# A change to a kernel

A Trainium2 kernel in Tile. Each change is traced through the code before it is run; then its result is given, and at the end why.

## The inputs

From the reference program:

~~~python
D_MODEL = 1024
BATCH = 1
SEQ = 512
DEPTH = 2
GRID_W = 64
CTX_LEN = 256
HEAD_DIM = 64
N_Q_HEADS = 8
N_KV_HEADS = 2
Q_PER_KV = N_Q_HEADS // N_KV_HEADS
ATTN_WIDTH = N_Q_HEADS * HEAD_DIM
KV_WIDTH = N_KV_HEADS * HEAD_DIM
WINDOW = 128
BLOCK = 128
ROPE_BASE = 10000.0
POOL_WINDOWS = (2, 4, 8, 16)
POOL_GROUP = 64
POOL_WIDTH = POOL_GROUP * len(POOL_WINDOWS)
CONV_WIDTH = 256
CONV_K = 31
N_BRANCH = 3
SPLIT_POOL = POOL_WIDTH
SPLIT_Q = SPLIT_POOL + ATTN_WIDTH
SPLIT_K = SPLIT_Q + KV_WIDTH
SPLIT_V = SPLIT_K + KV_WIDTH
SPLIT_CONV = SPLIT_V + 2 * CONV_WIDTH
IN_WIDTH = SPLIT_CONV + N_BRANCH * D_MODEL
D_FF = 4 * D_MODEL
ALPHA = (2 * DEPTH) ** 0.25
BETA = (8 * DEPTH) ** -0.25
LN_EPS = 1e-5
NEG = -1e30
kernel_name = "hybrid_pool_swa_conformer_deepnorm_dit"
_drawn_inputs = setup_inputs
def setup_inputs(seed: int = 0) -> dict:
    key = jax.random.key(seed)
    ks = jax.random.split(key, 32)
    f = jnp.float32
    D = D_MODEL
    def nrm(k, shape, s):
        return jax.random.normal(k, shape, f) * s
    return {
        "x": nrm(ks[0], (BATCH, SEQ, D), 1.0),
        "c": nrm(ks[1], (BATCH, D), 1.0),
        "ctx": nrm(ks[2], (BATCH, CTX_LEN, D), 1.0),
        "c_ctx": nrm(ks[3], (D,), 1.0),
        "w_mod": nrm(ks[4], (DEPTH, D, 6 * D), 0.5 * D ** -0.5),
        "b_mod": nrm(ks[5], (DEPTH, 6 * D), 0.02),
        "w_in": nrm(ks[6], (DEPTH, D, IN_WIDTH), D ** -0.5),
        "b_in": nrm(ks[7], (DEPTH, IN_WIDTH), 0.02),
        "pool_w": nrm(ks[8], (DEPTH, len(POOL_WINDOWS), POOL_GROUP, POOL_GROUP), POOL_GROUP ** -0.5),
        "pool_scale": 1.0 + nrm(ks[9], (DEPTH, POOL_WIDTH), 0.02),
        "w_pool_out": nrm(ks[10], (DEPTH, POOL_WIDTH, D), POOL_WIDTH ** -0.5),
        "attn_sink": nrm(ks[11], (DEPTH, N_Q_HEADS), 0.5),
        "w_attn_out": nrm(ks[12], (DEPTH, ATTN_WIDTH, D), ATTN_WIDTH ** -0.5),
        "conv_w": nrm(ks[13], (DEPTH, CONV_K, CONV_WIDTH), CONV_K ** -0.5),
        "conv_b": nrm(ks[14], (DEPTH, CONV_WIDTH), 0.02),
        "conv_ln_g": 1.0 + nrm(ks[15], (DEPTH, CONV_WIDTH), 0.02),
        "conv_ln_b": nrm(ks[16], (DEPTH, CONV_WIDTH), 0.02),
        "w_conv_out": nrm(ks[17], (DEPTH, CONV_WIDTH, D), CONV_WIDTH ** -0.5),
        "w_out": nrm(ks[18], (DEPTH, D, D), BETA * D ** -0.5),
        "ln1_g": 1.0 + nrm(ks[19], (DEPTH, D), 0.02),
        "ln1_b": nrm(ks[20], (DEPTH, D), 0.02),
        "w_mlp1": nrm(ks[21], (DEPTH, D, D_FF), D ** -0.5),
        "b_mlp1": nrm(ks[22], (DEPTH, D_FF), 0.02),
        "w_mlp2": nrm(ks[23], (DEPTH, D_FF, D), BETA * D_FF ** -0.5),
        "b_mlp2": nrm(ks[24], (DEPTH, D), 0.02),
        "ln2_g": 1.0 + nrm(ks[25], (DEPTH, D), 0.02),
        "ln2_b": nrm(ks[26], (DEPTH, D), 0.02),
    }
def setup_inputs(seed=0):
    import zlib
    import numpy as np
    out = dict(_drawn_inputs(seed))
    spreads = {}
    factors = {'ctx': 8.0,
     'c_ctx': 4.197,
     'b_mod': 3.352,
     'b_in': 8.0,
     'pool_scale': 8.0,
     'attn_sink': 8.0,
     'w_attn_out': 2.76,
     'conv_b': 8.0,
     'conv_ln_g': 8.0,
     'conv_ln_b': 8.0,
     'b_mlp1': 8.0,
     'b_mlp2': 8.0}
    for name, (base, spread) in spreads.items():
        noise = np.random.default_rng([zlib.crc32(name.encode()), seed]).standard_normal(out[name].shape)
        drawn = base * np.exp(spread * noise) if base else spread * noise
        out[name] = __import__('jax').numpy.asarray(drawn.astype(out[name].dtype))
    for name, factor in factors.items():
        out[name] = (out[name] * factor).astype(out[name].dtype)
    return out
~~~

## The kernel

This version passes the check below. Parts that the changes do not touch are left out, as marked.

~~~python
import math
from contextlib import ExitStack
import numpy as np
import concourse.bass as bass
import concourse.tile as tile
from concourse import mybir
from concourse._compat import with_exitstack
F32 = mybir.dt.float32
F32R = mybir.dt.float32r
AF = mybir.ActivationFunctionType
ALU = mybir.AluOpType
AX = mybir.AxisListType
PSUM = bass.MemoryType.PSUM
DRAM = bass.MemoryType.DRAM
P = 128
D = 1024
KD = D // P
TL, TC = 512, 256
TA = TL + TC
DEPTH = 2
NH, NKV, HD = 8, 2, 64
SCALE = HD ** -0.5
ALPHA = (2 * DEPTH) ** 0.25
EPS = 1e-5
NEG = -1e30
CK = 31
HALO = CK // 2
PADP = 8
RW = TL + 2 * HALO
RB = 6
NIN = 36
NF = 32
GRP = 4
NGRP = NF // GRP
NRING = 6
NEXTRA = 4
T_POOL, T_Q, T_K, T_V, T_A, T_B, T_G = 0, 2, 6, 7, 8, 10, 12
POOL_W = (2, 4, 8, 16)
SHUF = [(i + 16) % 32 for i in range(32)]
@with_exitstack
def backbone(ctx: ExitStack, tc: tile.TileContext, I: dict, out: bass.AP):
    nc = tc.nc
    V, S, G, T = nc.vector, nc.scalar, nc.gpsimd, nc.tensor
    cst = ctx.enter_context(tc.tile_pool(name="cst", bufs=1))
    ab = ctx.enter_context(tc.tile_pool(name="ab", bufs=1))
    dram = ctx.enter_context(tc.tile_pool(name="dram", bufs=1, space=DRAM))
    psa = ctx.enter_context(tc.tile_pool(name="psa", bufs=4, space=PSUM))
    cnt = {"n": 0}
    def uid(s):
        cnt["n"] += 1
        return f"{s}_{cnt['n']}"
    def bank(pool=None):
        return (pool or psa).tile([P, 512], F32, tag="ps", name=uid("ps"))
    def load(pool, ap, tag, **kw):
        t = pool.tile(list(ap.shape), F32, tag=tag, name=uid(tag), **kw)
        nc.sync.dma_start(out=t, in_=ap)
        return t
    ident = load(cst, I["ident"], "ident")
    idr = cst.tile([P, P], F32R, tag="idr", name="idr")
    V.tensor_copy(idr, ident)
    mhalf = cst.tile([P, 8], F32, tag="mhalf", name="mhalf")
    V.memset(mhalf, -0.5)
    sc = cst.tile([P, KD, 32], F32, tag="sc", name="sc")
    AB = [
        [ab.tile([P, KD, TA], F32R, tag=f"{n}{h}", name=f"act{n}{h}") for h in "hl"]
        for n in "ab"
    ]
    wp = ctx.enter_context(tc.tile_pool(name="wp", bufs=NRING))
    ring = {"n": 0, "lo": 0, "extra": None}
    def raw():
        return wp.tile([P, 512], F32, tag="raw", name=uid("raw"), bufs=6)
    def weight_unit(ap):
        r = raw()
        nc.sync.dma_start(out=r, in_=ap)
        n = NRING + (NEXTRA if ring["extra"] else 0)
        pool = wp if ring["n"] % n < NRING else ring["extra"]
        ring["n"] += 1
        wh = pool.tile([P, 512], F32R, tag="wh", name=uid("wh"))
        wl = pool.tile([P, 512], F32R, tag="wl", name=uid("wl"))
        S.copy(wh, r)
        ring["lo"] += 1
        e = V if ring["lo"] % 3 == 0 else G
        e.tensor_tensor(out=wl, in0=r, in1=wh[:].bitcast(F32), op=ALU.subtract)
        return wh, wl
    def weight_a(ap):
        u = [weight_unit(ap[:, c:c + 512]) for c in range(0, ap.shape[1], 512)]
        def at(hl, k):
            return u[k // 4][hl][:, (k % 4) * P:(k % 4 + 1) * P]
        return at
    def mm_a(w, x, ks, outs, w0=0):
        for n, k in enumerate(ks):
            first, last = n == 0, n == len(ks) - 1
            for hl, xs in ((0, (0, 1)), (1, (0,))):
                for xi in xs:
                    for ps, sl in outs:
                        T.matmul(ps, w(hl, w0 + n), x[xi][:, k, sl],
                                 start=(first and hl == 0 and xi == 0),
                                 stop=(last and hl == 1))
    def mm_b(ps, x, k0, n, tsl, w):
        for k in range(n):
            wh, wl = w[k]
            T.matmul(ps, x[0][:, k0 + k, tsl], wh, start=(k == 0), stop=False)
            T.matmul(ps, x[0][:, k0 + k, tsl], wl, start=False, stop=False)
            T.matmul(ps, x[1][:, k0 + k, tsl], wh, start=False, stop=(k == n - 1))
    modT = {}
    grow = {}
    def mod_steps(i, s, pool):
        ps = bank(pool)
# ... lines 109 to 121 left out
        if s in (2, 5):
            d = dram.tile([2, D], F32, tag=f"g{i}{s}", name=uid("gd"))
# ... lines 124 to 126 left out
        else:
            for h in range(2):
                T.transpose(ps[:, 256 + h * P:256 + (h + 1) * P], row[:, h * P:(h + 1) * P], ident)
            m = cst.tile([P, 2, 4, 2], F32, tag=f"mT{i % 2}{s}", name=uid("mT"))
# ... lines 131 to 137 left out
    def mod_section(i, s, pool=None):
        for _ in mod_steps(i, s, pool):
            pass
    LS, CS = slice(0, TL), slice(TL, TA)
    def split(hi, lo, src, eh, el):
        if eh is S:
            S.copy(hi, src)
        else:
            eh.tensor_copy(hi, src)
        el.tensor_tensor(out=lo, in0=src, in1=hi.bitcast(F32), op=ALU.subtract)
    def stats(pool, n):
        return pool.tile([P, n, 6], F32, tag="st", name=uid("st"), bufs=6)
    def ln_finish(pool, st):
        mv = pool.tile([P, 2], F32, tag="mv", name=uid("mv"), bufs=6)
        V.bn_aggr(mv, st)
        rs = pool.tile([P, 3], F32, tag="rs", name=uid("rs"), bufs=6)
        V.tensor_scalar(out=rs[:, 0:1], in0=mv[:, 1:2], scalar1=EPS, scalar2=None, op0=ALU.add)
        G.tensor_tensor(out=rs[:, 1:2], in0=rs[:, 0:1], in1=mhalf[:, 0:1], op=ALU.pow)
        V.scalar_tensor_tensor(out=rs[:, 2:3], in0=mv[:, 0:1], scalar=-1.0, in1=rs[:, 1:2],
                               op0=ALU.mult, op1=ALU.mult)
        return mv[:, 0:1], rs[:, 1:2], rs[:, 2:3]
    def normalise(pool, xt, nt):
        st = stats(pool, 2)
        for h in range(2):
            V.bn_stats(st[:, h, :], xt[:, h * 512:(h + 1) * 512])
        mu, rs, nmr = ln_finish(pool, st)
        V.tensor_scalar(out=nt[:, 0:512], in0=xt[:, 0:512], scalar1=mu, scalar2=rs,
                        op0=ALU.subtract, op1=ALU.mult)
        S.activation(nt[:, 512:1024], xt[:, 512:1024], AF.Identity, bias=nmr, scale=rs)
    def modulate(pool, nt, i, s, st, dst, tt):
        sh, scl = modT[i, s][:, st, :], modT[i, s + 1][:, st, :]
        for h in range(2):
            ps = bank()
            for k in range(4):
                kk = 4 * h + k
                T.transpose(ps[:, k * P:(k + 1) * P], nt[:, kk * P:(kk + 1) * P], ident)
            hf = pool.tile([P, 4, P], F32, tag="hf", name=uid("hf"), bufs=2)
            for k in range(4):
                kk = 4 * h + k
                src = ps[:, k * P:(k + 1) * P]
                if k % 2 == 0:
                    V.tensor_scalar(out=hf[:, k, :], in0=src, scalar1=scl[:, kk:kk + 1],
                                    scalar2=sh[:, kk:kk + 1], op0=ALU.mult, op1=ALU.add)
                else:
                    S.activation(hf[:, k, :], src, AF.Identity, bias=sh[:, kk:kk + 1],
                                 scale=scl[:, kk:kk + 1])
            sl = (slice(None), slice(4 * h, 4 * h + 4), slice(tt * P, (tt + 1) * P))
            split(dst[0][sl], dst[1][sl], hf[:, :, :], S, G)
    def conv_branch(pool, i, j, cvec, ps_a, ps_b, b_in, st, dst):
        n = TL if st == 0 else TC
        sg = pool.tile([P, RW], F32, tag="t", name=uid("sgb"), bufs=RB)
        S.activation(sg[:, :n], ps_b, AF.Sigmoid, bias=b_in[:, T_B + j:T_B + j + 1])
        gl = pool.tile([P, RW], F32, tag="t", name=uid("gl"), bufs=RB)[:, :n + 2 * HALO]
        G.memset(gl[:, 0:HALO], 0.0)
        G.memset(gl[:, HALO + n:], 0.0)
        V.scalar_tensor_tensor(out=gl[:, HALO:HALO + n], in0=ps_a,
                               scalar=b_in[:, T_A + j:T_A + j + 1], in1=sg[:, :n],
                               op0=ALU.add, op1=ALU.mult)
        acc = pool.tile([P, n], F32, tag=f"ca{st}", name=uid("ca"), bufs=2)
        V.tensor_scalar(out=acc, in0=gl[:, 0:n], scalar1=cvec[:, j, 0:1], scalar2=cvec[:, j, 31:32],
                        op0=ALU.mult, op1=ALU.add)
        for k in range(1, CK):
            V.scalar_tensor_tensor(out=acc, in0=gl[:, k:k + n], scalar=cvec[:, j, k:k + 1],
                                   in1=acc, op0=ALU.mult, op1=ALU.add)
        return acc
    def conv_norm(pool, cvec, accs, st, dst):
        n = TL if st == 0 else TC
        base = 0 if st == 0 else TL
        for b0 in range(0, n, 256):
            pts = [bank() for _ in range(2)]
            for q in range(2):
                c0 = b0 + q * P
                pt = bank()
                for j in range(2):
                    T.transpose(pt[:, j * P:(j + 1) * P], accs[j][:, c0:c0 + P], ident)
                sb = stats(pool, 1)
                V.bn_stats(sb[:, 0, :], pt[:, 0:256])
                mu, rs, _ = ln_finish(pool, sb)
                nt = pool.tile([P, RW], F32, tag="t", name=uid("cn"), bufs=RB)[:, :256]
                V.tensor_scalar(out=nt, in0=pt[:, 0:256], scalar1=mu, scalar2=rs,
                                op0=ALU.subtract, op1=ALU.mult)
                for j in range(2):
                    T.transpose(pts[j][:, q * P:(q + 1) * P], nt[:, j * P:(j + 1) * P], ident)
            for j in range(2):
                g, b = cvec[:, j, 32:33], cvec[:, j, 33:34]
                y = pool.tile([P, RW], F32, tag="t", name=uid("cy"), bufs=RB)[:, :256]
                V.tensor_scalar(out=y, in0=pts[j][:, 0:256], scalar1=g, scalar2=b,
                                op0=ALU.mult, op1=ALU.add)
                sg = pool.tile([P, RW], F32, tag="t", name=uid("cs"), bufs=RB)[:, :256]
                S.activation(sg, y, AF.Sigmoid)
                V.tensor_mul(y, y, sg)
                sl = (slice(None), 2 + j, slice(base + b0, base + b0 + 256))
                split(dst[0][sl], dst[1][sl], y[:, :], S, G)
    def pool_branch(pool, j, ps, b_in, inv, st, dst):
        n = TL if st == 0 else TC
        base = 0 if st == 0 else TL
        w = n + 2 * PADP
        up = pool.tile([P, RW], F32, tag="t", name=uid("up"), bufs=RB)[:, :w]
        G.memset(up[:, 0:PADP], 0.0)
        G.memset(up[:, PADP + n:], 0.0)
        S.activation(up[:, PADP:PADP + n], ps, AF.Identity, bias=b_in[:, T_POOL + j:T_POOL + j + 1])
        prev, lvl = up, 0
        s = {}
        for lvl in range(1, 2 * j + 3):
            o = 1 << (lvl - 1)
            t = pool.tile([P, RW], F32, tag="t", name=uid("pw"), bufs=RB)[:, :w]
            r0 = 64 if lvl == 2 * j + 2 else 0
            lo = o // 2
            hi_ = o - lo if o == 1 else lo
            if o == 1:
                a, b = prev[r0:, 0:w - 1], prev[r0:, 1:w]
                G.tensor_tensor(out=t[r0:, 1:w], in0=a, in1=b, op=ALU.add)
                valid = (1, w)
            else:
                v0, v1 = valid
                a, b = prev[r0:, v0:v1 - 2 * lo], prev[r0:, v0 + 2 * lo:v1]
                G.tensor_tensor(out=t[r0:, v0 + lo:v1 - lo], in0=a, in1=b, op=ALU.add)
                valid = (v0 + lo, v1 - lo)
            s[lvl] = t
            prev = t
        d = pool.tile([P, RW], F32, tag="t", name=uid("pd"), bufs=RB)[:, :n]
        for h in range(2):
            lvl = 2 * j + 1 + h
            r = slice(64 * h, 64 * h + 64)
            t = s[lvl]
            V.scalar_tensor_tensor(out=d[r, :], in0=t[r, PADP:PADP + n], scalar=1.0 / (1 << lvl),
                                   in1=up[r, PADP:PADP + n], op0=ALU.mult, op1=ALU.subtract)
            for e, c in ((0, 0), (1, n - 8)):
                V.tensor_mul(d[r, c:c + 8], t[r, PADP + c:PADP + c + 8], inv[r, j, e * 8:e * 8 + 8])
                V.tensor_sub(d[r, c:c + 8], d[r, c:c + 8], up[r, PADP + c:PADP + c + 8])
        sl = (slice(None), 4 + j, slice(base, base + n))
        split(dst[0][sl], dst[1][sl], d[:, :], S, G)
    def rope(pool, qf, cs):
        sh = pool.tile([P, TL], F32, tag="rs1", name=uid("rsh"), bufs=1)
        V.stream_shuffle(out=sh, in_=qf[:, LS], mask=SHUF)
        G.tensor_tensor(out=sh, in0=sh, in1=cs[:, 1, :], op=ALU.mult)
        V.tensor_mul(qf[:, LS], qf[:, LS], cs[:, 0, :])
        V.tensor_add(qf[:, LS], qf[:, LS], sh)
    def softmax_pv(pool, pp, g, heads, Pt, nk, vtiles, negm, sums, V_, sink, dst, qsl):
        es = pp.tile([P, 4], F32, tag="es", name=uid("es"), bufs=2)
# ... lines 278 to 284 left out
        for n, vt in enumerate(vtiles):
# ... lines 286 to 288 left out
            ph = pp.tile([P, 512], F32R, tag="pth", name=uid("pth"), bufs=2)
            pl = pp.tile([P, 512], F32R, tag="ptl", name=uid("ptl"), bufs=2)
# ... lines 291 to 295 left out
        t1 = pp.tile([64, 4, P], F32, tag="t1", name=uid("t1"), bufs=1)
        S.copy(t1, po[64:128, :].rearrange("p (a q) -> p a q", a=4))
        ot = pp.tile([P, 2, P], F32, tag="ot", name=uid("ot"), bufs=2)
# ... lines 299 to 301 left out
        sl = (slice(None), slice(4 + 2 * g, 6 + 2 * g), qsl)
        split(dst[0][sl], dst[1][sl], ot[:, :, :], S, V)
    def attn_ctx(pool, pp, pss, g, nb, Q, KH, KL, V_, nsink, sink, dst):
        qsl = slice(TL + nb * P, TL + (nb + 1) * P)
        s = pss.tile([P, 1024], F32, tag="S", name=uid("S"))
        for a in range(4):
            o = s[:, a * 256:(a + 1) * 256]
            T.matmul(o, Q[a][:, qsl], KH[g][:, CS], start=True, stop=False)
            T.matmul(o, Q[a][:, qsl], KL[g][:, CS], start=False, stop=True)
        negm = pp.tile([P, 4], F32, tag="ngm", name=uid("ngm"), bufs=2)
        mx = pp.tile([P, 4], F32, tag="mx", name=uid("mx"), bufs=2)
        V.tensor_reduce(out=mx, in_=s.rearrange("p (a k) -> p a k", a=4), axis=AX.X, op=ALU.max)
        V.scalar_tensor_tensor(out=negm, in0=mx, scalar=-SCALE, in1=nsink[:, 4 * g:4 * g + 4],
                               op0=ALU.mult, op1=ALU.min)
        sums = pp.tile([P, 4], F32, tag="sums", name=uid("sums"), bufs=2)
        Pt = []
        for a in range(4):
            p = pp.tile([P, 640], F32, tag="P", name=uid("P"), bufs=4)
            S.activation(p[:, :256], s[:, a * 256:(a + 1) * 256], AF.Exp, bias=negm[:, a:a + 1],
                         scale=SCALE, accum_out=sums[:, a:a + 1])
            Pt.append(p[:, :256])
        softmax_pv(pool, pp, g, None, Pt, 256, [4, 5], negm, sums, V_, sink, dst, qsl)
    def attn_lat(pool, pp, pss, g, n, Q, KH, KL, V_, nsink, sink, dst, masks):
# ... lines 325 to 329 left out
        negm = pp.tile([P, 4], F32, tag="ngm", name=uid("ngm"), bufs=2)
        mx = pp.tile([P, 4], F32, tag="mx", name=uid("mx"), bufs=2)
        sums = pp.tile([P, 4], F32, tag="sums", name=uid("sums"), bufs=2)
        Pt = []
        for a in range(4):
            s = pss.tile([P, 1024], F32, tag="S", name=uid("S"))
# ... lines 336 to 348 left out
            V.scalar_tensor_tensor(out=negm[:, a:a + 1], in0=mx[:, a:a + 1], scalar=-SCALE,
                                   in1=nsink[:, 4 * g + a:4 * g + a + 1], op0=ALU.mult, op1=ALU.min)
            p = pp.tile([P, 640], F32, tag="P", name=uid("P"), bufs=4)
            S.activation(p[:, :nk], o, AF.Exp, bias=negm[:, a:a + 1], scale=SCALE,
                         accum_out=sums[:, a:a + 1])
            Pt.append(p[:, :nk])
        softmax_pv(pool, pp, g, None, Pt, nk, list(range(t0, t1 + 1)) + [4, 5], negm, sums, V_, sink,
                   dst, qsl)
    def w_phase(i, A, B, has_ctx, fill):
        outs_all = [(0, LS), (1, CS)] if has_ctx else [(0, LS)]
        W = TA if has_ctx else TL
        with ExitStack() as ph:
            sm = ph.enter_context(tc.tile_pool(name=f"smW{i}", bufs=1, reuse_waits="tile"))
            b_in = load(sm, I["b_in"][i], "b_in")
            cvec = load(sm, I["cvec"][i], "cvec")
            inv = load(sm, I["inv"], "inv")
            psc = load(sm, I["psc"][i], "psc")
            sink = load(sm, I["sink"][i], "sink")
            nsink = sm.tile([P, NH], F32, tag="nsink", name=uid("nsink"))
            V.tensor_scalar(out=nsink, in0=sink, scalar1=-1.0, scalar2=None, op0=ALU.mult)
            bg = sm.tile([P, 3 * KD], F32, tag="bg", name=uid("bg"))
            V.tensor_scalar(out=bg, in0=b_in[:, T_G:], scalar1=0.5, scalar2=None, op0=ALU.mult)
            mg = ph.enter_context(tc.tile_pool(name=f"mg{i}", bufs=3, reuse_waits="tile"))
            sgd = [dram.tile([P, W], F32, tag=f"sg{i}{m}", name=uid("sgd")) for m in range(KD)]
            mfd = [dram.tile([P, W], F32, tag=f"mf{i}{m}", name=uid("mfd")) for m in range(KD)]
            def proj(t, both):
                w = weight_a(I["win"][i, t])
                o = [(bank()[:, :TL], LS)]
                if both:
                    o.append((bank()[:, :TC], CS))
                mm_a(w, A, range(KD), o)
                return [x[0] for x in o]
            def gate(m, b):
                t = KD * b + m
                g = mg.tile([P, W], F32, tag="sg", name=uid("sg"))
                for ps, sl in zip(proj(T_G + t, has_ctx), (LS, CS)):
                    S.activation(g[:, sl], ps, AF.Tanh, bias=bg[:, t:t + 1], scale=0.5)
                return g
            def branch(w, ks, w0, g):
                o = [(bank()[:, :sl.stop - sl.start], sl) for _, sl in outs_all]
                mm_a(w, B, ks, o, w0)
                for ps, sl in o:
                    V.scalar_tensor_tensor(out=g[:, sl], in0=g[:, sl], scalar=1.0, in1=ps,
                                           op0=ALU.add, op1=ALU.mult)
            with ExitStack() as mix:
                kv = mix.enter_context(tc.tile_pool(name=f"kv{i}", bufs=1, reuse_waits="tile"))
                pss = mix.enter_context(tc.tile_pool(name=f"pss{i}", bufs=2, space=PSUM, reuse_waits="tile"))
                cs = load(kv, I["cs"], "cs")
                masks = kv.tile([P, 2, P], F32R, tag="masks", name=uid("masks"))
                KH = [kv.tile([P, TA], F32R, tag=f"kh{g}", name=uid("kh")) for g in range(NKV)]
                KL = [kv.tile([P, TA], F32R, tag=f"kl{g}", name=uid("kl")) for g in range(NKV)]
                V_ = kv.tile([P, 6, NKV, P], F32R, tag="V", name=uid("V"))
                def evac(ps, t):
                    qf = kv.tile([P, TA], F32, tag="qf", name=uid("qf"))
                    for st, p_ in enumerate(ps):
                        sl = (LS, CS)[st]
                        S.activation(qf[:, sl], p_, AF.Identity, bias=b_in[:, t:t + 1])
                    return qf
                def queries(g):
                    Q = [kv.tile([P, W], F32R, tag=f"q{a}", name=uid("q")) for a in range(4)]
                    for jj in range(2):
                        t = T_Q + 2 * g + jj
                        qf = evac(proj(t, has_ctx), t)
                        rope(kv, qf, cs)
                        for par in range(2):
                            r = slice(64 * par, 64 * par + 64)
                            ro = slice(64 - 64 * par, 128 - 64 * par)
                            q = Q[2 * jj + par]
                            V.tensor_copy(q[r, :W], qf[r, :W])
                            V.tensor_tensor(out=q[ro, :W], in0=qf[r, :W], in1=q[r, :W].bitcast(F32),
                                            op=ALU.subtract)
                    return Q
                with ExitStack() as t12:
                    cp = t12.enter_context(tc.tile_pool(name=f"cp{i}", bufs=1, reuse_waits="tile"))
                    mraw = load(cp, I["masks"], "mraw")
                    V.tensor_copy(masks, mraw)
                    accs = {0: [], 1: []}
                    for j in range(2):
                        pa = proj(T_A + j, has_ctx)
                        pb = proj(T_B + j, has_ctx)
                        for st in range(len(pa)):
                            accs[st].append(conv_branch(cp, i, j, cvec, pa[st], pb[st], b_in, st, B))
                    for j in range(2):
                        pu = proj(T_POOL + j, has_ctx)
                        for st in range(len(pu)):
                            pool_branch(cp, j, pu[st], b_in, inv, st, B)
                    for j in range(2):
                        pw = load(cp, I["poolw"][i, j], "pw")
                        pwh = cp.tile([P, P], F32R, tag="pwh", name=uid("pwh"))
                        pwl = cp.tile([P, P], F32R, tag="pwl", name=uid("pwl"))
                        split(pwh[:, :], pwl[:, :], pw[:, :], S, V)
                        for st, sl in outs_all:
                            n = TL if st == 0 else TC
                            ps = bank()[:, :n]
                            x = (B[0][:, 4 + j, sl], B[1][:, 4 + j, sl])
                            T.matmul(ps, pwh, x[0], start=True, stop=False)
                            T.matmul(ps, pwh, x[1], start=False, stop=False)
                            T.matmul(ps, pwl, x[0], start=False, stop=True)
                            y = cp.tile([P, RW], F32, tag="t", name=uid("py"), bufs=RB)
                            S.activation(y[:, :n], ps, AF.Identity, scale=psc[:, j:j + 1])
                            split(B[0][:, j, sl], B[1][:, j, sl], y[:, :n], V, G)
                    kf = evac(proj(T_K, True), T_K)
                    rope(kv, kf, cs)
                    for g in range(NKV):
# ... lines 453 to 455 left out
                        for r2 in (0, 64):
                            V.tensor_tensor(out=KL[g][r2:r2 + 64, :], in0=kf[r, :],
                                            in1=KH[g][r, :].bitcast(F32), op=ALU.subtract)
                    vf = evac(proj(T_V, True), T_V)
                    for t0 in (0, 4):
                        nt = 4 if t0 == 0 else 2
                        pt = bank()
                        for t in range(nt):
                            T.transpose(pt[:, t * P:(t + 1) * P], vf[:, (t0 + t) * P:(t0 + t + 1) * P], ident)
# ... lines 465 to 467 left out
                            S.copy(vh, src[:, :, g, :])
                            V.tensor_tensor(out=vl, in0=src[:, :, g, :], in1=vh.bitcast(F32), op=ALU.subtract)
                    Q = queries(0)
                    for st, _ in outs_all:
                        conv_norm(cp, cvec, accs[st], st, B)
                pp = mix.enter_context(tc.tile_pool(name=f"pp{i}", bufs=1, reuse_waits="tile"))
                def attend(g, Q):
                    for n in range(4):
                        attn_lat(kv, pp, pss, g, n, Q, KH, KL, V_, nsink, sink, B, masks)
                    if has_ctx:
                        for nb in range(2):
                            attn_ctx(kv, pp, pss, g, nb, Q, KH, KL, V_, nsink, sink, B)
                attend(0, Q)
                for m in range(KD):
                    nc.sync.dma_start(out=sgd[m], in_=gate(m, 1))
                attend(1, queries(1))
                for m in range(KD):
                    w = weight_a(I["wbr"][i, m][:, 0:4 * P])
                    d = []
                    for n, b in enumerate((0, 2)):
                        g = gate(m, b)
                        branch(w, (2 * n, 2 * n + 1), 2 * n, g)
                        d.append(g)
                    G.tensor_tensor(out=d[0], in0=d[0], in1=d[1], op=ALU.add)
                    nc.sync.dma_start(out=mfd[m], in_=d[0])
                fill()
            fin = ph.enter_context(tc.tile_pool(name=f"fin{i}", bufs=3, reuse_waits="tile"))
            for m in range(KD):
                w = weight_a(I["wbr"][i, m][:, 4 * P:8 * P])
                g = fin.tile([P, W], F32, tag="g", name=uid("fg"))
                nc.sync.dma_start(out=g, in_=sgd[m])
                d = fin.tile([P, W], F32, tag="d", name=uid("fd"))
                nc.sync.dma_start(out=d, in_=mfd[m])
                branch(w, (4, 5, 6, 7), 0, g)
                V.tensor_add(d, d, g)
                split(A[0][:, m, :W], A[1][:, m, :W], d[:, :], S, G)
    xres = {}
    def m_phase(i, A, B, has_ctx, last, todo):
        NT = 6 if has_ctx else 4
        with ExitStack() as ph:
            wx = ph.enter_context(tc.tile_pool(name=f"wx{i}", bufs=NEXTRA, reuse_waits="tile"))
            sm = ph.enter_context(tc.tile_pool(name=f"smM{i}", bufs=1, reuse_waits="tile"))
            psb = ph.enter_context(tc.tile_pool(name=f"psbM{i}", bufs=3, space=PSUM, reuse_waits="tile"))
            psm = ph.enter_context(tc.tile_pool(name=f"psmM{i}", bufs=1, space=PSUM, reuse_waits="tile"))
            ring["extra"] = wx
            b1 = load(sm, I["b1"][i], "b1")
            def fillers():
                for a in todo:
                    yield from mod_steps(*a, psm)
            filler = fillers()
            def fill(n):
                for _ in range(n):
                    next(filler, None)
            def bcast(ap, name):
                t = sm.tile([P, D], F32, tag="bc", name=uid(name), bufs=4)
                nc.sync.dma_start(out=t, in_=ap.partition_broadcast(P))
                return t
            def rows(tag):
                return [sm.tile([P, D], F32, tag="R", name=uid(tag), bufs=NT) for _ in range(NT)]
            def half(src, h):
                t = sm.tile([P, 512], F32, tag="xh", name=uid("xh"), bufs=2)
                nc.sync.dma_start(out=t, in_=src[:, h * 512:(h + 1) * 512])
                return t
            def post(y, st, lng, lnb):
                mu, rs, nmr = ln_finish(sm, st)
                for h in range(2):
                    sl = slice(h * 512, h * 512 + 512)
                    S.activation(y[:, sl], y[:, sl], AF.Identity, bias=nmr, scale=rs)
                    V.tensor_mul(y[:, sl], y[:, sl], lng[:, sl])
                    G.tensor_tensor(out=y[:, sl], in0=y[:, sl], in1=lnb[:, sl], op=ALU.add)
            def norm_mod(y, li, s, tt):
                nt = sm.tile([P, D], F32, tag="nt", name=uid("nt"), bufs=1)
                normalise(sm, y, nt)
                modulate(sm, nt, li, s, tt // 4, B, tt)
            gb = [bcast(grow[i, 2][st], "g1") for st in range(2 if has_ctx else 1)]
            lng, lnb = bcast(I["ln1_g"][i], "lng"), bcast(I["ln1_b"][i], "lnb")
            R = rows("R")
            sts = [stats(sm, 2) for _ in range(NT)]
            x1d = [dram.tile([P, D], F32, tag=f"x1_{i}_{tt}", name=uid("x1d")) for tt in range(NT)]
            for h in range(2):
                ws = [weight_unit(I["wout"][i, h, k]) for k in range(KD)]
                hs = slice(h * 512, (h + 1) * 512)
                for tt in range(NT):
                    xh = half(xres[tt], h)
                    ps = bank(psb)
                    mm_b(ps, A, 0, KD, slice(tt * P, (tt + 1) * P), ws)
                    V.scalar_tensor_tensor(out=R[tt][:, hs], in0=ps, scalar=0.5, in1=gb[tt // 4][:, hs],
                                           op0=ALU.mult, op1=ALU.mult)
                    V.scalar_tensor_tensor(out=R[tt][:, hs], in0=xh, scalar=ALPHA, in1=R[tt][:, hs],
                                           op0=ALU.mult, op1=ALU.add)
                    V.bn_stats(sts[tt][:, h, :], R[tt][:, hs])
                    if h == 1:
                        post(R[tt], sts[tt], lng, lnb)
                        nc.sync.dma_start(out=x1d[tt], in_=R[tt])
                        norm_mod(R[tt], i, 3, tt)
            gb = [bcast(grow[i, 5][st], "g2") for st in range(2 if has_ctx else 1)] if (i, 5) in grow else None
            acc = rows("acc")
            for t in acc:
                nc.sync.dma_start(out=t, in_=I["b2"][i].partition_broadcast(P))
            halves = [slice(0, 256), slice(256, 512)] + ([CS] if has_ctx else [])
            streams = [LS] + ([CS] if has_ctx else [])
            def hidden(ps, sl, ft, k):
                n = sl.stop - sl.start
                r = sm.tile([P, TL], F32, tag="hr", name=uid("hr"), bufs=2)[:, :n]
                S.activation(r, ps, AF.Relu, bias=b1[:, ft:ft + 1])
                S.activation(r, r, AF.Square)
                split(A[0][:, k, sl], A[1][:, k, sl], r, V, V)
            for gI in range(NGRP):
                base = (gI % 2) * GRP
                if gI == 0:
                    w = [weight_a(I["w1"][i, f]) for f in range(GRP)]
                    for sl in halves:
                        for f in range(GRP):
                            ps = bank()[:, :256]
                            mm_a(w[f], B, range(KD), [(ps, sl)])
                            hidden(ps, sl, f, base + f)
                else:
                    for f in range(GRP):
                        ft = gI * GRP + f
                        w = weight_a(I["w1"][i, ft])
                        o = [(bank()[:, :sl.stop - sl.start], sl) for sl in streams]
                        mm_a(w, B, range(KD), o)
                        for ps, sl in o:
                            hidden(ps, sl, ft, base + f)
                        fill(2)
                if gI == NGRP - 3:
                    gb = [bcast(grow[i, 5][st], "g2") for st in range(2 if has_ctx else 1)]
                    lng, lnb = bcast(I["ln2_g"][i], "lng"), bcast(I["ln2_b"][i], "lnb")
                    sts = [stats(sm, 2) for _ in range(NT)]
                lastg = gI == NGRP - 1
                ws = {}
                order = [(h, tt) for h in range(2) for tt in range(NT)]
                if lastg:
                    order = [(h, tt) for tt in range(NT) for h in range(2)]
                for h, tt in order:
                    if h not in ws:
                        ws[h] = [weight_unit(I["w2"][i, gI, h, k]) for k in range(GRP)]
                    ps = bank(psb)
                    mm_b(ps, A, base, GRP, slice(tt * P, (tt + 1) * P), ws[h])
                    hs = slice(h * 512, (h + 1) * 512)
# ... lines 608 to 615 left out
                    t = sm.tile([P, TL], F32, tag="hr", name=uid("hr"), bufs=2)
# ... lines 617 to 625 left out
                    if tt < 4:
                        xres[tt] = dram.tile([P, D], F32, tag=f"x2_{i}_{tt}", name=uid("x2d"))
# ... lines 628 to 630 left out
    A, B = AB
    for tt in range(6):
        xres[tt] = I["x"][tt * P:(tt + 1) * P, :] if tt < 4 else I["ctx"][(tt - 4) * P:(tt - 3) * P, :]
    with tc.tile_pool(name="init", bufs=1, reuse_waits="tile") as ip:
# ... lines 635 to 637 left out
        nT = ip.tile([P, KD, TA], F32, tag="nT", name="nT")
        for tt in range(6):
            xt = ip.tile([P, D], F32, tag="xt", name=uid("xt"), bufs=6)
# ... lines 641 to 663 left out
    def fill_w(i):
        def f():
            if i == 0:
                for s in (2, 3, 4):
                    mod_section(0, s)
        return f
    for i in range(DEPTH):
# ... lines 671 to 674 left out
        A, B = B, A
def _pack(inp):
# ... lines 677 to 687 left out
    def cols(w, n):
        return w.reshape(DEPTH, KD, P, n, P).transpose(0, 3, 2, 1, 4).reshape(DEPTH, n, P, KD * P)
    o["win"] = cols(a["w_in"], NIN)
    o["b_in"] = a["b_in"].reshape(DEPTH, NIN, P).transpose(0, 2, 1)
    pw = np.zeros((DEPTH, 2, 2, 64, 2, 64), f)
# ... lines 693 to 698 left out
    o["wbr"] = cols(br, KD)
    o["sink"] = np.repeat(a["attn_sink"][:, None, :], P, axis=1)
    cv = np.zeros((DEPTH, P, 2, 34), f)
    cv[..., 0:CK] = a["conv_w"].reshape(DEPTH, CK, 2, P).transpose(0, 3, 2, 1)
    for n, k in enumerate(("conv_b", "conv_ln_g", "conv_ln_b")):
        cv[..., CK + n] = a[k].reshape(DEPTH, 2, P).transpose(0, 2, 1)
    o["cvec"] = cv
    o["wout"] = a["w_out"].reshape(DEPTH, KD, P, 2, 512).transpose(0, 3, 1, 2, 4)
    o["w1"] = cols(a["w_mlp1"], NF)
    o["b1"] = a["b_mlp1"].reshape(DEPTH, NF, P).transpose(0, 2, 1)
    o["w2"] = a["w_mlp2"].reshape(DEPTH, NGRP, GRP, P, 2, 512).transpose(0, 1, 4, 2, 3, 5)
    o["b2"] = a["b_mlp2"]
    for k in ("ln1_g", "ln1_b", "ln2_g", "ln2_b"):
        o[k] = a[k]
    o["ident"] = np.eye(P, dtype=f)
    t = np.arange(TL)
    inv = (f(10000.0) ** (-np.arange(16, dtype=f) / f(16))).astype(f)
    p = np.arange(P) % HD
    e = p % 32
    pos = np.where((p // 32 == 0)[:, None], (t // 64)[None], (t % 64)[None]).astype(f)
    ang = pos * inv[e % 16][:, None]
    sign = np.where(e < 16, f(-1), f(1))[:, None]
    o["cs"] = np.stack([np.cos(ang), np.sin(ang) * sign], axis=1).astype(f)
    q, k = np.arange(P)[:, None], np.arange(P)[None]
    o["masks"] = np.stack([np.where(k >= q, 0, NEG), np.where(k <= q, 0, NEG)], axis=1).astype(f)
    iv = np.zeros((P, 2, 16), f)
    for g, w in enumerate(POOL_W):
        tt = np.arange(8)
        left = tt + w // 2 - np.maximum(tt - w // 2, 0)
        n = 64
        tr = n - 8 + tt
        right = np.minimum(tr + w // 2, n) - (tr - w // 2)
        iv[64 * (g % 2):64 * (g % 2) + 64, g // 2] = np.concatenate([1.0 / left, 1.0 / right])
    o["inv"] = iv
    return {k: np.ascontiguousarray(v, dtype=v.dtype) for k, v in o.items()}
def kernel(**inputs):
    import concourse.bacc as bacc
    from concourse.bass_utils import run_bass_kernel_spmd
    arrays = {f"in_{k}": v for k, v in _pack(inputs).items()}
    nc = bacc.Bacc("TRN2", target_bir_lowering=False, num_devices=1)
    I = {
        k[3:]: nc.dram_tensor(k, v.shape, mybir.dt.from_np(v.dtype), kind="ExternalInput").ap()
        for k, v in arrays.items()
    }
    out = nc.dram_tensor("out_0", (TL, D), F32, kind="ExternalOutput").ap()
# ... lines 744 to 748 left out
~~~

## The check

Each version is built for the chip and then run in the instruction-level simulator with its race detector on. The run must end, and the outputs must be finite and agree with the reference within bounds. A version can fail by a data race, a semaphore race, a deadlock, NaN or inf, wrong values, a read of memory that it has not written, or a refusal by the build. The simulator fills memory that was never written with NaN and refuses most reads of bytes that still belong to an earlier tile. Tile gives a tile its slot at its first write; tiles of one tag take their slots in the order in which the code first writes them, while other ready work may be reordered; a deadlock over slots is found when the kernel is built. The race detector takes semaphore waits and drains, with what follows from them, as order. Queue order serves between TensorE's matmuls and transposes, except in the row-tile case below; on another engine it does not order a compute instruction's write after an earlier compute instruction's read, whatever the distance. It also counts as data races, when nothing orders them, two engines on one PSUM bank and 32-partition quadrant, reads included; two matmuls from different row tiles of one tiling mode into one bank and quadrant; and two Pool instructions in which different Q7 cores both read or both write the same 16 partitions, the cores being counted from each operand's start partition. A wait on an engine's compute instruction covers its earlier compute instructions. Most reads of SBUF or PSUM bytes last written under another tensor's name are refused, padding included.

## Change 1, to the kernel above

~~~diff
--- before.py
+++ after.py
@@ -27,7 +27,7 @@
 HALO = CK // 2
 PADP = 8
 RW = TL + 2 * HALO
-RB = 6
+RB = 5
 NIN = 36
 NF = 32
 GRP = 4
@@ -44,7 +44,7 @@
     cst = ctx.enter_context(tc.tile_pool(name="cst", bufs=1))
     ab = ctx.enter_context(tc.tile_pool(name="ab", bufs=1))
     dram = ctx.enter_context(tc.tile_pool(name="dram", bufs=1, space=DRAM))
-    psa = ctx.enter_context(tc.tile_pool(name="psa", bufs=4, space=PSUM))
+    psa = ctx.enter_context(tc.tile_pool(name="psa", bufs=2, space=PSUM))
     cnt = {"n": 0}
     def uid(s):
         cnt["n"] += 1
@@ -68,7 +68,7 @@
     wp = ctx.enter_context(tc.tile_pool(name="wp", bufs=NRING))
     ring = {"n": 0, "lo": 0, "extra": None}
     def raw():
-        return wp.tile([P, 512], F32, tag="raw", name=uid("raw"), bufs=6)
+        return wp.tile([P, 512], F32, tag="raw", name=uid("raw"), bufs=5)
     def weight_unit(ap):
         r = raw()
         nc.sync.dma_start(out=r, in_=ap)
@@ -183,16 +183,19 @@
                                  scale=scl[:, kk:kk + 1])
             sl = (slice(None), slice(4 * h, 4 * h + 4), slice(tt * P, (tt + 1) * P))
             split(dst[0][sl], dst[1][sl], hf[:, :, :], S, G)
-    def conv_branch(pool, i, j, cvec, ps_a, ps_b, b_in, st, dst):
+    def glu(pool, j, ps_a, ps_b, b_in, st):
         n = TL if st == 0 else TC
         sg = pool.tile([P, RW], F32, tag="t", name=uid("sgb"), bufs=RB)
         S.activation(sg[:, :n], ps_b, AF.Sigmoid, bias=b_in[:, T_B + j:T_B + j + 1])
-        gl = pool.tile([P, RW], F32, tag="t", name=uid("gl"), bufs=RB)[:, :n + 2 * HALO]
+        gl = pool.tile([P, n + 2 * HALO], F32, tag=f"gl{st}", name=uid("gl"), bufs=2)
         G.memset(gl[:, 0:HALO], 0.0)
         G.memset(gl[:, HALO + n:], 0.0)
-        V.scalar_tensor_tensor(out=gl[:, HALO:HALO + n], in0=ps_a,
-                               scalar=b_in[:, T_A + j:T_A + j + 1], in1=sg[:, :n],
-                               op0=ALU.add, op1=ALU.mult)
+        mid = gl[:, HALO:HALO + n]
+        S.activation(mid, ps_a, AF.Identity, bias=b_in[:, T_A + j:T_A + j + 1])
+        G.tensor_tensor(out=mid, in0=mid, in1=sg[:, :n], op=ALU.mult)
+        return gl
+    def conv(pool, j, cvec, gl, st):
+        n = TL if st == 0 else TC
         acc = pool.tile([P, n], F32, tag=f"ca{st}", name=uid("ca"), bufs=2)
         V.tensor_scalar(out=acc, in0=gl[:, 0:n], scalar1=cvec[:, j, 0:1], scalar2=cvec[:, j, 31:32],
                         op0=ALU.mult, op1=ALU.add)
@@ -371,11 +374,12 @@
             mg = ph.enter_context(tc.tile_pool(name=f"mg{i}", bufs=3, reuse_waits="tile"))
             sgd = [dram.tile([P, W], F32, tag=f"sg{i}{m}", name=uid("sgd")) for m in range(KD)]
             mfd = [dram.tile([P, W], F32, tag=f"mf{i}{m}", name=uid("mfd")) for m in range(KD)]
+            psg = ph.enter_context(tc.tile_pool(name=f"psg{i}", bufs=2, space=PSUM, reuse_waits="tile"))
             def proj(t, both):
                 w = weight_a(I["win"][i, t])
-                o = [(bank()[:, :TL], LS)]
+                o = [(bank(psg)[:, :TL], LS)]
                 if both:
-                    o.append((bank()[:, :TC], CS))
+                    o.append((bank(psg)[:, :TC], CS))
                 mm_a(w, A, range(KD), o)
                 return [x[0] for x in o]
             def gate(m, b):
@@ -385,7 +389,7 @@
                     S.activation(g[:, sl], ps, AF.Tanh, bias=bg[:, t:t + 1], scale=0.5)
                 return g
             def branch(w, ks, w0, g):
-                o = [(bank()[:, :sl.stop - sl.start], sl) for _, sl in outs_all]
+                o = [(bank(psg)[:, :sl.stop - sl.start], sl) for _, sl in outs_all]
                 mm_a(w, B, ks, o, w0)
                 for ps, sl in o:
                     V.scalar_tensor_tensor(out=g[:, sl], in0=g[:, sl], scalar=1.0, in1=ps,
@@ -420,33 +424,15 @@
                     return Q
                 with ExitStack() as t12:
                     cp = t12.enter_context(tc.tile_pool(name=f"cp{i}", bufs=1, reuse_waits="tile"))
-                    mraw = load(cp, I["masks"], "mraw")
-                    V.tensor_copy(masks, mraw)
-                    accs = {0: [], 1: []}
+                    mraw = cp.tile([P, RW], F32, tag="t", name=uid("mraw"), bufs=RB)[:, :2 * P]
+                    nc.sync.dma_start(out=mraw, in_=I["masks"])
+                    V.tensor_copy(masks, mraw.rearrange("p (m k) -> p m k", m=2))
+                    gls = {}
                     for j in range(2):
                         pa = proj(T_A + j, has_ctx)
                         pb = proj(T_B + j, has_ctx)
                         for st in range(len(pa)):
-                            accs[st].append(conv_branch(cp, i, j, cvec, pa[st], pb[st], b_in, st, B))
-                    for j in range(2):
-                        pu = proj(T_POOL + j, has_ctx)
-                        for st in range(len(pu)):
-                            pool_branch(cp, j, pu[st], b_in, inv, st, B)
-                    for j in range(2):
-                        pw = load(cp, I["poolw"][i, j], "pw")
-                        pwh = cp.tile([P, P], F32R, tag="pwh", name=uid("pwh"))
-                        pwl = cp.tile([P, P], F32R, tag="pwl", name=uid("pwl"))
-                        split(pwh[:, :], pwl[:, :], pw[:, :], S, V)
-                        for st, sl in outs_all:
-                            n = TL if st == 0 else TC
-                            ps = bank()[:, :n]
-                            x = (B[0][:, 4 + j, sl], B[1][:, 4 + j, sl])
-                            T.matmul(ps, pwh, x[0], start=True, stop=False)
-                            T.matmul(ps, pwh, x[1], start=False, stop=False)
-                            T.matmul(ps, pwl, x[0], start=False, stop=True)
-                            y = cp.tile([P, RW], F32, tag="t", name=uid("py"), bufs=RB)
-                            S.activation(y[:, :n], ps, AF.Identity, scale=psc[:, j:j + 1])
-                            split(B[0][:, j, sl], B[1][:, j, sl], y[:, :n], V, G)
+                            gls[j, st] = glu(cp, j, pa[st], pb[st], b_in, st)
                     kf = evac(proj(T_K, True), T_K)
                     rope(kv, kf, cs)
                     for g in range(NKV):
@@ -468,6 +454,29 @@
                             S.copy(vh, src[:, :, g, :])
                             V.tensor_tensor(out=vl, in0=src[:, :, g, :], in1=vh.bitcast(F32), op=ALU.subtract)
                     Q = queries(0)
+                    for j in range(2):
+                        pu = proj(T_POOL + j, has_ctx)
+                        for st in range(len(pu)):
+                            pool_branch(cp, j, pu[st], b_in, inv, st, B)
+                    for j in range(2):
+                        pw = cp.tile([P, RW], F32, tag="t", name=uid("pw"), bufs=RB)[:, :P]
+                        nc.sync.dma_start(out=pw, in_=I["poolw"][i, j])
+                        pwh = cp.tile([P, P], F32R, tag="pwh", name=uid("pwh"))
+                        pwl = cp.tile([P, P], F32R, tag="pwl", name=uid("pwl"))
+                        split(pwh[:, :], pwl[:, :], pw, S, V)
+                        for st, sl in outs_all:
+                            n = TL if st == 0 else TC
+                            ps = bank()[:, :n]
+                            x = (B[0][:, 4 + j, sl], B[1][:, 4 + j, sl])
+                            T.matmul(ps, pwh, x[0], start=True, stop=False)
+                            T.matmul(ps, pwh, x[1], start=False, stop=False)
+                            T.matmul(ps, pwl, x[0], start=False, stop=True)
+                            y = cp.tile([P, RW], F32, tag="t", name=uid("py"), bufs=RB)
+                            S.activation(y[:, :n], ps, AF.Identity, scale=psc[:, j:j + 1])
+                            split(B[0][:, j, sl], B[1][:, j, sl], y[:, :n], V, G)
+                    for m in range(KD):
+                        nc.sync.dma_start(out=sgd[m], in_=gate(m, 1))
+                    accs = {st: [conv(cp, j, cvec, gls[j, st], st) for j in range(2)] for st, _ in outs_all}
                     for st, _ in outs_all:
                         conv_norm(cp, cvec, accs[st], st, B)
                 pp = mix.enter_context(tc.tile_pool(name=f"pp{i}", bufs=1, reuse_waits="tile"))
@@ -478,9 +487,8 @@
                         for nb in range(2):
                             attn_ctx(kv, pp, pss, g, nb, Q, KH, KL, V_, nsink, sink, B)
                 attend(0, Q)
-                for m in range(KD):
-                    nc.sync.dma_start(out=sgd[m], in_=gate(m, 1))
-                attend(1, queries(1))
+                Q = queries(1)
+                attend(1, Q)
                 for m in range(KD):
                     w = weight_a(I["wbr"][i, m][:, 0:4 * P])
                     d = []
@@ -507,7 +515,7 @@
         with ExitStack() as ph:
             wx = ph.enter_context(tc.tile_pool(name=f"wx{i}", bufs=NEXTRA, reuse_waits="tile"))
             sm = ph.enter_context(tc.tile_pool(name=f"smM{i}", bufs=1, reuse_waits="tile"))
-            psb = ph.enter_context(tc.tile_pool(name=f"psbM{i}", bufs=3, space=PSUM, reuse_waits="tile"))
+            psb = ph.enter_context(tc.tile_pool(name=f"psbM{i}", bufs=5, space=PSUM, reuse_waits="tile"))
             psm = ph.enter_context(tc.tile_pool(name=f"psmM{i}", bufs=1, space=PSUM, reuse_waits="tile"))
             ring["extra"] = wx
             b1 = load(sm, I["b1"][i], "b1")
@@ -544,10 +552,14 @@
             R = rows("R")
             sts = [stats(sm, 2) for _ in range(NT)]
             x1d = [dram.tile([P, D], F32, tag=f"x1_{i}_{tt}", name=uid("x1d")) for tt in range(NT)]
-            for h in range(2):
+            passes = [(0, range(4)), (1, range(4))]
+            if has_ctx:
+                passes = [(0, range(4)), (1, range(NT)), (0, range(4, NT))]
+            seen = set()
+            for h, tts in passes:
                 ws = [weight_unit(I["wout"][i, h, k]) for k in range(KD)]
                 hs = slice(h * 512, (h + 1) * 512)
-                for tt in range(NT):
+                for tt in tts:
                     xh = half(xres[tt], h)
                     ps = bank(psb)
                     mm_b(ps, A, 0, KD, slice(tt * P, (tt + 1) * P), ws)
@@ -556,10 +568,11 @@
                     V.scalar_tensor_tensor(out=R[tt][:, hs], in0=xh, scalar=ALPHA, in1=R[tt][:, hs],
                                            op0=ALU.mult, op1=ALU.add)
                     V.bn_stats(sts[tt][:, h, :], R[tt][:, hs])
-                    if h == 1:
+                    if tt in seen:
                         post(R[tt], sts[tt], lng, lnb)
                         nc.sync.dma_start(out=x1d[tt], in_=R[tt])
                         norm_mod(R[tt], i, 3, tt)
+                    seen.add(tt)
             gb = [bcast(grow[i, 5][st], "g2") for st in range(2 if has_ctx else 1)] if (i, 5) in grow else None
             acc = rows("acc")
             for t in acc:
@@ -578,14 +591,14 @@
                     w = [weight_a(I["w1"][i, f]) for f in range(GRP)]
                     for sl in halves:
                         for f in range(GRP):
-                            ps = bank()[:, :256]
+                            ps = bank(psb)[:, :256]
                             mm_a(w[f], B, range(KD), [(ps, sl)])
                             hidden(ps, sl, f, base + f)
                 else:
                     for f in range(GRP):
                         ft = gI * GRP + f
                         w = weight_a(I["w1"][i, ft])
-                        o = [(bank()[:, :sl.stop - sl.start], sl) for sl in streams]
+                        o = [(bank(psb)[:, :sl.stop - sl.start], sl) for sl in streams]
                         mm_a(w, B, range(KD), o)
                         for ps, sl in o:
                             hidden(ps, sl, ft, base + f)
@@ -720,7 +733,7 @@
     sign = np.where(e < 16, f(-1), f(1))[:, None]
     o["cs"] = np.stack([np.cos(ang), np.sin(ang) * sign], axis=1).astype(f)
     q, k = np.arange(P)[:, None], np.arange(P)[None]
-    o["masks"] = np.stack([np.where(k >= q, 0, NEG), np.where(k <= q, 0, NEG)], axis=1).astype(f)
+    o["masks"] = np.concatenate([np.where(k >= q, 0, NEG), np.where(k <= q, 0, NEG)], axis=1).astype(f)
     iv = np.zeros((P, 2, 16), f)
     for g, w in enumerate(POOL_W):
         tt = np.arange(8)
~~~

### Trace

1. Hunks in order.
 - `RB` 6→5: tag "t" in `cp`. `psa` 4→2 banks. `raw` 6→5.
 - `conv_branch` becomes `glu` (tags `gl0`, `gl1`, 2 slots each; ScalarE evacuates `ps_a`, GpSimd multiplies) and `conv` (tag `ca{st}`).
 - New PSUM pool `psg`, 2 banks, for `proj` and `branch`.
 - Mix block: `mraw` and `pw` move into tag "t"; K, V and `queries(0)` come before the pool branch; the gate-1 loop moves ahead of the convolutions; `conv_norm` is still called last.
 - `attend(1, Q)`: same values under a name.
 - `psb` 3→5. The `wout` loop becomes `passes` with `seen`. MLP1 banks move from `psa` to `psb`.
 - `masks` is packed as `[128, 256]`.

2. Bank totals. In the W phase, `psa` has 2, `psg` has 2, and `pss` has two tiles `[P, 1024]` F32, 4 KiB each, so 4 banks: 2+2+4 = 8. In the M phase, 2+5+1 = 8. The Trainium skill gives 8 banks of 2 KiB per partition, so both phases fit exactly. The init lines are partly left out and are not summed.

3. Tag "t" with five slots. The longest chain is `pool_branch` with j=1: `up`, levels 1, 2, 3, 4, then `d`, six tiles. Does `d` have a slot? Level 1 is last read when level 2 is made, and level 2 when level 3 is made; the final loop reads `s[3]`, `s[4]` and `up`. So only `up`, levels 3 and 4, and `d` must be live together, four tiles. Slots come from a free pool, so `d` can take level 1's. `conv_norm` holds one `nt`, or `y` and `sg`; `pw` with `y` is two. `mraw` is freed by its copy. Five are enough.

4. `proj` in two `psg` banks. With context, `pa` takes both banks, then `pb` needs two more. Is `pa` freed without `pb`? The old reader was `V.scalar_tensor_tensor` with `in1=sg`, which needs `ps_b`. The new reader is `S.activation(mid, ps_a, AF.Identity, ...)`; it needs only `ps_a`, `b_in` and the `gl` slot. `sg` enters afterwards in `G.tensor_tensor(out=mid, in0=mid, in1=sg[:, :n], ...)`, which reads only SBUF, as GpSimd must. It is written in the code after the sigmoid of `ps_b`, so the scheduler has to take it ahead of the blocked `pb` matmul. No data dependence forbids that, and `gl0`, `gl1` have a slot for each j. This relies on reordering, so it is possible but not settled as a failure.

5. `glu` and `conv` contents. The columns of `gl` are 0..14, 15..15+n-1 and 15+n..n+29: two memsets and `mid`, so all n+30 are written. `conv` reads `gl[:, k:k+n]` for k=0..30, last column n+29. The values match the old expression `(ps_a + bias) * sg`. Four tiles are kept in `gls`, two per stream, equal to the two slots per tag. When st=0, j runs 0 then 1, in the tag's order. Closed.

6. Masks. `np.concatenate(..., axis=1)` gives columns 0..127 for the first mask and 128..255 for the second; `rearrange("p (m k) -> p m k", m=2)` gives `[P, 2, 128]`, matching `masks`. Closed.

7. Moved work. Pool branch writes `B[..][:, 4+j]`, the pool matmuls read them, and `attend(0, Q)` overwrites 4 and 5 only later; Tile orders that. The gate-1 loop reads `A`, not `B`, and stores to `sgd`, read in the `fin` loop. `queries(0)` needs `kv` tiles only. Closed.

8. The `wout` passes. With context, tt 0..3 go h=0 then h=1; tt 4, 5 go h=1 in the second pass, h=0 in the third. `tt in seen` is true at the second visit, when both `sts[tt][:, h, :]` halves and both halves of `R[tt]` are written. Without context the order is the old one over four tiles. Closed. MLP1 takes at most two banks at a time from five, and `hidden` frees them.

9. Remaining users of `psa`. `modulate` and the V transpose take one bank per trip. `softmax_pv` is partly left out. `conv_norm` is printed whole and has no hunk, so its `bank()` calls still go to `psa`, now with two slots. By tiles:
 - `pts = [bank() for _ in range(2)]` names two tiles, no slot yet.
 - q=0: `pt = bank()`; its first transpose takes slot 0. `bn_stats` and `V.tensor_scalar(out=nt, ...)` read it.
 - q=0, j=0: `T.transpose(pts[0][:, 0:128], ...)` takes slot 1.
 - q=0, j=1: `pts[1]` takes slot 0 once the first `pt` has been read by the `nt` instruction, which stands earlier. Fine so far.
 - q=1: a new `pt` needs a slot for `T.transpose(pt[:, j * P:(j + 1) * P], accs[j]...)`.

10. Can either `pts` tile be released before that? Their only readers are `V.tensor_scalar(out=y, in0=pts[j][:, 0:256], ...)`, after the q loop, and those read columns 128..255 too. These are written by `T.transpose(pts[j][:, q * P:...], nt[...])` at q=1, which needs `nt`, made from the second `pt`. So second `pt` waits for a `pts` slot; the `pts` release waits for `y`; `y` waits for the q=1 transposes; those wait for `nt`, which waits for the second `pt`. The cycle is closed.

11. Could reordering avoid it? If the second `pt` were written before `pts[1]`, the need would be met differently, but tiles of one tag are first written in code order, and `pts[0]`, `pts[1]` come before it. The size does not help: each tile is a full bank and `bank` passes no `bufs` of its own. With four slots, three were needed and it fitted. `conv_norm` runs in layer 0 at st=0, b0=0, so the cycle is met there.

12. Weighing. The `psg` reordering of step 4 is only a possibility; the `conv_norm` cycle holds on every schedule, since three PSUM tiles must be live at once with two slots. The forecast is that the build will find a slot deadlock in `psa` at the second `pt` of `conv_norm`, before any value can be compared.

Verdict before the run: it deadlocks (chance of passing: 4 in 100).

### Result

The version deadlocked.

~~~text
DeadlockException: Deadlock detected!
Tile S_374_2158 (needed by I-2159, InstMatmult from kernel.py::341) is waiting for a slot of tag 'S' of pool 'pss0' (bufs=2); all of that tag's slots are held by S_370_2138, S_372_2148.
Tile ps_326_2010 (needed by I-2011, InstMatmult from kernel.py::215) is waiting for a slot of tag 'ps' of pool 'psa' (bufs=2); all of that tag's slots are held by ps_319_1993, ps_320_1994.
Tile q_517_2703 (needed by I-2777, InstTensorCopy from kernel.py::421) is waiting for a slot of tag 'q0' of pool 'kv0' (bufs=1); all of that tag's slots are held by q_169_925.
Tile q_518_2704 (needed by I-2779, InstTensorCopy from kernel.py::421) is waiting for a slot of tag 'q1' of pool 'kv0' (bufs=1); all of that tag's slots are held by q_170_926.
Tile ps_701_3442 (needed by I-3444, InstMatmult from kernel.py::96) is waiting for a slot of tag 'ps' of pool 'psg0' (bufs=2); all of that tag's slots are held by ps_537_2793, ps_538_2794.
Tile qf_539_2843 (needed by I-2844, InstActivation from kernel.py::409) is waiting for a slot of tag 'qf' of pool 'kv0' (bufs=1); all of that tag's slots are held by qf_529_2769.
Tile wh_721_3602 (needed by I-3604, InstTensorCopy from kernel.py::80) is waiting for a slot of tag 'wh' of pool 'wp' (bufs=6); all of that tag's slots are held by wh_692_3425, wh_696_3432, wh_699_3438, wh_707_3513, wh_710_3519, wh_717_3595.
Tile raw_745_3770 (needed by I-3771, InstDMACopy from kernel.py::74) is waiting for a slot of tag 'raw' of pool 'wp' (bufs=5); all of that tag's slots are held by raw_720_3600, raw_723_3606, raw_731_3681, raw_734_3687, raw_741_3763.
If the tiles on a line above must be live at the same time, raise bufs= for their tag or give some of them another tag.
  line 757, in kernel: with tile.TileContext(nc) as tc:
~~~

## Trying a fix

Steps 9 to 11 found this: `psa0`'s counterpart here is `psa` (bufs=2), with `ps_319_1993` and `ps_320_1994` as the two `pts` and `ps_326_2010` as the second `pt`. The waits for S, q, psg, qf and weights follow. Packing both `pts` in one bank leaves two live.

~~~diff
--- before.py
+++ after.py
@@ -208,5 +208,5 @@
         base = 0 if st == 0 else TL
         for b0 in range(0, n, 256):
-            pts = [bank() for _ in range(2)]
+            pts = bank()
             for q in range(2):
                 c0 = b0 + q * P
@@ -221,9 +221,9 @@
                                 op0=ALU.subtract, op1=ALU.mult)
                 for j in range(2):
-                    T.transpose(pts[j][:, q * P:(q + 1) * P], nt[:, j * P:(j + 1) * P], ident)
+                    T.transpose(pts[:, (2 * j + q) * P:(2 * j + q + 1) * P], nt[:, j * P:(j + 1) * P], ident)
             for j in range(2):
                 g, b = cvec[:, j, 32:33], cvec[:, j, 33:34]
                 y = pool.tile([P, RW], F32, tag="t", name=uid("cy"), bufs=RB)[:, :256]
-                V.tensor_scalar(out=y, in0=pts[j][:, 0:256], scalar1=g, scalar2=b,
+                V.tensor_scalar(out=y, in0=pts[:, j * 256:(j + 1) * 256], scalar1=g, scalar2=b,
                                 op0=ALU.mult, op1=ALU.add)
                 sg = pool.tile([P, RW], F32, tag="t", name=uid("cs"), bufs=RB)[:, :256]
~~~

One `pts` bank and one `pt` are live, so the second `pt` reuses the first one's slot. The four transposes fill disjoint 128-column blocks, and each `y` reads its own 256, all written. PSUM totals stay at 8. The remaining risk is the part of `softmax_pv` left out, which likely keeps `po` and one transposed bank in two slots, and faults in the later phases that this deadlock hid. Passing is likely. Chance of passing: 86 in 100.

The patched version passed the check.

The run confirms that `conv_norm` completes with one `pts` bank beside `pt`; the patched version was not run on a chip. The patch cures the fault and keeps all of the change, but `y` for j=0 can no longer overlap the j=1 transposes, now in its bank. "`psa0`'s counterpart" is false: no such pool is printed. The forecast's remark on `softmax_pv` guessed at left-out lines. Passing `psg` to `conv_norm` for `pts` is another, untested place.

## Why change 1 failed

A slot is held until the last access of its tile, here a read, is done, and the tiles of one tag are first written in code order. The first half is borne out by the message and the second is stated with the check. Three tiles of `conv_norm` must be live at the second `pt`. Before the change `bufs=4` covered them with one slot to spare; `bufs=2` does not.

On a chip. The build stops while the instructions are being ordered, so no program exists and nothing reaches a chip.

The trace in hindsight. Steps 9 to 11 decided it and hold. Step 7 is wrong that `queries(0)` needs `kv` tiles only: it calls `proj`, which also reads `A` and takes weight slots and `psg` banks. Step 9's list of `psa` users leaves out the pool matmuls, `ps = bank()[:, :n]`, which take one bank per trip, and `mod_section(0, s)` in `fill_w`, whose `bank(pool)` falls back to `psa`. The count of three live tiles against two slots recounts correctly, as do the 8 banks of both phases. The doubt in step 4, that `pb` needs `psg` slots still held by `pa`, did not become a failure: the patched version keeps that hunk and passes. Step 3's list of users of tag "t" leaves out `sg` in `glu`, which is held until the GpSimd multiply; the five slots pass there as well. Step 9 needed nothing hidden for `conv_norm`, which is printed whole; it set `softmax_pv`, partly left out, aside. The left-out lines would show what that function takes from `psa`; the patched version passes with `psa` at two slots. Step 2 left the init phase unsummed; its lines are partly left out, and the pass of the patched version shows that it fits.

To carry over. When a change lowers `bufs` of a shared PSUM pool, count the simultaneously live tiles in every remaining caller, helpers without a hunk included, and follow which tile must be released before the next one's first write.
